# A change to a kernel

A Trainium2 kernel in Tile. Each change is traced through the code before it is run; then its result is given, and at the end why.

## The inputs

From the reference program:

~~~python
D_MODEL = 1024
BATCH = 1
SEQ = 512
DEPTH = 2
GRID_W = 64
CTX_LEN = 256
D_FF = 4 * D_MODEL
N_MOD = 6
MLA_HEADS = 8
QK_NOPE = 64
QK_ROPE = 32
QK_DIM = QK_NOPE + QK_ROPE
V_DIM = 64
MLA_WIDTH = MLA_HEADS * V_DIM
Q_LORA = 256
KV_LORA = 128
AXIS_DIM = QK_ROPE // 2
ROPE_THETA = 10000.0
Q_BLOCK = 128
SM_SCALE = 1.0 / math.sqrt(QK_DIM)
CONF_WIDTH = 256
CONF_K = 31
SC_WIDTH = 256
SC_K = 3
MIX_WIDTH = MLA_WIDTH + CONF_WIDTH + SC_WIDTH
Q_END = Q_LORA
KV_START = Q_END
KV_END = KV_START + KV_LORA
ROPE_END = KV_END + QK_ROPE
CONF_END = ROPE_END + 2 * CONF_WIDTH
IN_WIDTH = CONF_END + 3 * SC_WIDTH
EPS = 1e-6
DEPTH_2 = 1
HEAD_DIM = 64
ROPE_DIMS = HEAD_DIM // 4
ROPE_THETA_2 = 500000.0
NORM_EPS = 1e-6
NEG_INF = -1e30
NSA_HEADS = 8
NSA_KV_GROUPS = 2
NSA_Q_PER_KV = NSA_HEADS // NSA_KV_GROUPS
CMP_BLOCK = 32
CMP_STRIDE = 16
CMP_HIDDEN = 256
SLC_BLOCK = 64
SLC_TOPN = 16
FORCE_SCORE = 1e3
WIN = 512
NSA_QBLOCK = 64
DIL_PATTERNS = ((128, 1), (512, 4), (2048, 16))
def setup_inputs(seed=0):
    out = dict(first_inputs(seed))
    for name, value in second_inputs(seed + 1).items():
        if name != "x":
            out[name + "_2"] = value
    return out
def setup_inputs(seed=0):
    import zlib
    import numpy as np
    out = dict(_drawn_inputs(seed))
    spreads = {}
    factors = {'g_q': 4.124,
     'conf_dw_b': 3.534,
     'conf_ln_b': 4.733,
     'norm1_g_2': 4.546,
     'nsa_q_norm_2': 8.0,
     'nsa_k_norm_2': 8.0,
     'cmp_pe_k_2': 6.522,
     'dil_q_norm_2': 8.0,
     'dil_k_norm_2': 8.0,
     'cmp_pe_v_2': 6.922,
     'norm2_g_2': 8.0}
    for name, (base, spread) in spreads.items():
        noise = np.random.default_rng([zlib.crc32(name.encode()), seed]).standard_normal(out[name].shape)
        drawn = base * np.exp(spread * noise) if base else spread * noise
        out[name] = __import__('jax').numpy.asarray(drawn.astype(out[name].dtype))
    for name, factor in factors.items():
        out[name] = (out[name] * factor).astype(out[name].dtype)
    return out
~~~

## The kernel

This version passes the check below. Parts that the changes do not touch are left out, as marked.

~~~python
import numpy as np
import concourse.bass as bass
import concourse.tile as tile
from concourse import mybir
F32 = mybir.dt.float32
F32R = mybir.dt.float32r
BF16 = mybir.dt.bfloat16
I32 = mybir.dt.int32
AF = mybir.ActivationFunctionType
OP = mybir.AluOpType
AX = mybir.AxisListType
PSUM = bass.MemoryType.PSUM
D, S, SC, T = 1024, 512, 256, 768
NK = 8
EPS = 1e-6
# ... lines 16 to 21 left out
VOFF = {}
# ... lines 23 to 26 left out
        _o += _c
for _n, _c in (("c", 16), ("norm1_g_2", 8), ("norm2_g_2", 8), ("hn", 10), ("pe", 32)):
    VOFF[_n] = (_o, _c)
    _o += _c
NV = _o
# ... lines 32 to 38 stand in the diff
NWH = 3
NG2 = 32
GATE_AT = {"p": 1, ("c", 0): 1, ("c", 2): 1} | {("n",) + x: 1 for x in ((0, 1), (0, 3), (1, 2), (2, 0), (2, 3), (3, 2))} | {("d", jp, qb): 1 for jp in range(2) for qb in range(4) if jp + qb < 4}
NGA = 6
PQ_AT = (10, 10, 11, 12, 13)
# ... lines 44 to 62 left out
CN_P = (2, 3)
# ... lines 64 to 66 left out
AN_P = (3, 5)
# ... lines 68 to 76 left out
NTB = S // TBW
# ... lines 78 to 88 left out
def axial_tables():
    f = np.float32
    row = np.repeat(np.arange(8), 64).astype(f)
    col = np.tile(np.arange(64), 8).astype(f)
    inv = (1.0 / (f(10000.0) ** (np.arange(0, 16, 2, dtype=f) / f(16)))).astype(f)
    ar, ac = row[:, None] * inv, col[:, None] * inv
# ... lines 95 to 98 left out
    c[:, SC:] = np.cos(ang).T
    s[:, SC:] = (np.sin(ang) * sgn).T
    tq = np.concatenate([np.ones((64, T), f), c, s], 0)
    tk = np.concatenate([c, s, np.zeros((64, T), f)], 0)
    return tq, tk
def pack(inp):
    i = {k: np.asarray(v) for k, v in inp.items()}
    o = {}
    o["xT"] = i["x"][0].T.reshape(8, 128, S)
    o["cT"] = i["ctx"][0].T.reshape(8, 128, SC)
# ... lines 109 to 120 left out
    vec.append(np.tile(np.concatenate(hn, 0).T, (2, 1)))
# ... lines 122 to 149 left out
    tq, tk = axial_tables()
# ... lines 151 to 173 left out
def pack2(i, o):
# ... lines 175 to 209 left out
    c, s = rope2_tables(np.arange(S))
# ... lines 211 to 231 left out
class K:
    def __init__(self, tc, a, out):
        self.tc, self.nc, self.a, self.out = tc, tc.nc, a, out
        self.es = __import__("contextlib").ExitStack()
        self.cp = self.es.enter_context(tc.tile_pool(name="cp", bufs=1))
        self.ps = self.es.enter_context(tc.tile_pool(name="ps", bufs=4, space=PSUM))
# ... lines 238 to 243 stand in the diff
        self.n += 1
        return f"{s}_{self.n}"
    def acc(self):
        return self.ps.tile([128, 1024], F32, tag="a", name=self.nm("a"), bufs=2)
    def acc1(self):
        return self.ps.tile([128, 512], F32, tag="b", name=self.nm("b"), bufs=4)
    def t(self, tag, shape, dt=F32, bufs=None, pool=None):
        if pool is None and 512 < shape[-1] <= T + 4:
            return self.sp.tile([128, T + 4], dt, tag="g", name=self.nm(tag), bufs=NG)[:, :shape[-1]]
        return (pool or self.sp).tile(shape, dt, tag=tag, name=self.nm(tag), bufs=bufs)
    def split(self, raw, shape):
        nc = self.nc
        hi = self.t("wh", shape, F32R, NWH, self.wp)
        lo = self.t("wl", shape, F32R, NWH, self.wp)
        nc.scalar.copy(hi, raw)
        nc.vector.tensor_tensor(lo, raw, hi, op=OP.subtract)
        return hi, lo
    def wunit(self, ap, shape=(128, 8, 128)):
        raw = self.t("raw", list(shape), F32, NRAW, self.wp)
        self.nc.sync.dma_start(out=raw, in_=ap)
        return self.split(raw, list(shape))
    def take(self, key, hold=False):
        if not self.ready:
            self.ready.append((self.plan[0][0], self.plan.popleft()[1]()))
        k, w = self.ready.popleft()
        assert k == key, (k, key)
        self.held += hold
        while self.plan and len(self.ready) + self.held + (not hold) < NWH:
            self.ready.append((self.plan[0][0], self.plan.popleft()[1]()))
# ... lines 273 to 289 left out
    def ct(self, tag, w):
        return self.t("PTq", [128, 512], F32, 6)[:, :w]
    def rstd(self, mean_ps, n, t=None):
        nc = self.nc
        v, y = (t(x, n) if t else self.t(x, [128, T])[:, :n] for x in ("rs_v", "rs_y"))
        nc.scalar.activation(y, mean_ps, AF.Abs_reciprocal_sqrt, bias=self.eps)
        nc.scalar.activation(v, y, AF.Square)
        nc.vector.scalar_tensor_tensor(v, mean_ps, EPS, v, op0=OP.add, op1=OP.mult)
        nc.vector.scalar_tensor_tensor(y, v, 3.0, y, op0=OP.subtract, op1=OP.mult)
        return y
# ... lines 300 to 302 left out
    def cols_rstd(self, p, n):
        nc = self.nc
        m = n // 128
        x, y, h, u = (self.t("rc", [128, 8], bufs=16)[:, :m] for _ in range(4))
        nc.vector.tensor_scalar(x, p[:, :m], EPS, None, op0=OP.add)
        nc.vector.tensor_scalar(y.bitcast(I32), x.bitcast(I32), -0.5, 1597463007.0, op0=OP.mult, op1=OP.add)
        nc.vector.tensor_tensor(h, y, y, op=OP.mult)
        nc.vector.tensor_tensor(h, h, x, op=OP.mult)
        nc.vector.scalar_tensor_tensor(y, h, 3.0, y, op0=OP.subtract, op1=OP.mult)
        nc.vector.scalar_tensor_tensor(h, y, CUB[0] / 4, y, op0=OP.mult, op1=OP.mult)
        nc.vector.tensor_tensor(h, h, x, op=OP.mult)
        nc.vector.scalar_tensor_tensor(u, h, CUB[1], h, op0=OP.subtract, op1=OP.mult)
# ... lines 315 to 344 left out
    def sumsq_add(self, acc, c, n, dst=None):
# ... lines 346 to 350 left out
        nc.vector.tensor_tensor(acc, acc, s, op=OP.add)
        return acc
    def setup(self):
# ... lines 354 to 372 left out
        self.eps = cp.tile([128, 1], F32, name="eps")
        nc.gpsimd.memset(self.eps, EPS)
        self.load_xc()
        self.x = [cp.tile([128, S], F32, name=f"x{k}") for k in range(8)]
        for k in range(8):
            nc.sync.dma_start(out=self.x[k][:, :256], in_=a["xT"][k, :, :256])
        o, _ = VOFF["c"]
# ... lines 380 to 382 left out
    def load_xc(self):
        self.xc = []
        for i in range(0, 8, 3):
            t = self.t("xc", [128, T])
            for k in range(i, min(i + 3, 8)):
                c = t[:, (k - i) * SC:(k - i) * SC + SC]
                self.nc.sync.dma_start(out=c, in_=self.a["cT"][k])
                self.xc.append(c)
    def xa(self, k, c0, c1):
        return self.xc[k][:, c0:c1] if c1 <= SC else self.x[k][:, c0 - SC:c1 - SC]
    def pipe(self, tasks):
        live, now = [], 0
        end = object()
        def go(g):
            n = next(g, end)
            if n is not end:
                live.append((now + n, g))
        for t in tasks:
# ... lines 401 to 405 left out
            for _, x in due:
                go(x)
        while live:
            now = min(d for d, _ in live)
            due, live[:] = [x for x in live if x[0] <= now], [x for x in live if x[0] > now]
            for _, x in due:
# ... lines 412 to 416 left out
                return
            n -= 1
    def g(self, l, name):
        o, c = VOFF[(l, name)] if l is not None else VOFF[name]
        return self.vecn[:, o:o + c]
# ... lines 422 to 433 stand in the diff
        return r
    def mod_group(self, l, g, ws):
        nc = self.nc
        p = self.acc1()
# ... lines 438 to 444 stand in the diff
            nc.tensor.transpose(q[:, c * 128:c * 128 + 128], row[:, c * 128:c * 128 + 128], self.eye)
        m = self.mod[l][:, 2 * g:2 * g + 2, :]
        nc.vector.tensor_reduce(m, q.rearrange("p (c j r) -> p c r j", c=2, j=4)[:, :, 0:2, :], axis=AX.X, op=OP.add)
        b = self.v(l, "b_mod")[:, 2 * g:2 * g + 2]
        nc.vector.tensor_tensor(m, m, b[:, :, None].to_broadcast([128, 2, 2]), op=OP.add)
    def mods(self, todo):
        def step(i):
            ws = self.mw or self.mod_load(*todo[i])
            self.mod_group(*todo[i], ws)
            self.mw = self.mod_load(*todo[i + 1]) if i + 1 < len(todo) else None
        return [lambda i=i: step(i) for i in range(len(todo))]
    def tick(self, upto=1000):
        if self.fq and self.nfq < upto:
            self.nfq += 1
            self.fq.popleft()()
    def mod_fold(self, l, j, gname, plus_one, k0, k1):
        r = self.cp.tile([128, k1 - k0, 2], F32, name=self.nm("mf"))
        g = self.g(l, gname)[:, k0:k1, None].to_broadcast([128, k1 - k0, 2])
        m = self.mod[l][:, 8 * j + k0:8 * j + k1, :]
        if plus_one:
            self.nc.vector.scalar_tensor_tensor(r, m, 1.0, g, op0=OP.add, op1=OP.mult)
# ... lines 466 to 468 left out
    def fold(self, l, j, gname, plus_one, k):
        key = l, j, k // 2
        if key not in self.folds:
            self.folds[key] = self.mod_fold(l, j, gname, plus_one, k // 2 * 2, k // 2 * 2 + 2)
        return self.folds[key][:, k % 2]
    def hbuf(self):
        return (self.t("hh", [128, T], F32R), self.t("hl", [128, T], F32R))
    def pieces(self, r):
        return [(s, max(r[0], a), min(r[1], b)) for s, a, b in ((1, 0, SC), (0, SC, T)) if r[0] < b and r[1] > a]
    def prenorm(self, l, j, gname, mean, hs, rg):
        nc = self.nc
        x0, x1 = rg
        if RT_M:
            y = self.cols_rstd(mean, x1 - x0)
            yield
            r = self.spread(mean, y, x1 - x0, self.ct if KEEP else None)
        else:
            r = self.rstd(mean, x1 - x0, self.ct)
        sh = self.mod[l][:, 8 * j:8 * j + 8, :]
        for k in range(8):
            gs = self.fold(l, j + 1, gname, True, k)
            t = self.ct("pn_t", x1 - x0)
            for s, a, b in self.pieces(rg):
                hi, lo = hs[k][0][:, a:b], hs[k][1][:, a:b]
                u = t[:, a - x0:b - x0]
                nc.vector.scalar_tensor_tensor(u, self.xa(k, a, b), gs[:, s:s + 1], r[:, a - x0:b - x0], op0=OP.mult, op1=OP.mult)
                nc.scalar.activation(hi, u, AF.Identity, bias=sh[:, k, s:s + 1])
                nc.vector.scalar_tensor_tensor(lo, u, sh[:, k, s:s + 1], hi, op0=OP.add, op1=OP.subtract)
            yield
    def chain(self, l, j, gname, Y, ssq, nxt, hs, rg):
        nc = self.nc
        x0, x1 = rg
        w = x1 - x0
        r = yield from self.rstd_of(ssq, w, 1024, RT_C, self.ct, KEEP)
        mean = None
        for k in range(8):
            t = self.ct("pn_t", w)
            mg = self.fold(l, j, gname, False, k)
            nc.vector.tensor_tensor(t, Y[k][:, x0:x1], r, op=OP.mult)
            for s, a, b in self.pieces(rg):
                x = self.xa(k, a, b)
                nc.vector.scalar_tensor_tensor(x, t[:, a - x0:b - x0], mg[:, s:s + 1], x, op0=OP.mult, op1=OP.add)
            mean = self.meansq_x(mean, k, rg, nxt)
            yield
# ... lines 513 to 519 stand in the diff
        w = x1 - x0
        s = self.ct("sqt", w)
        for _, a, b in self.pieces(rg):
            nc.scalar.activation(s[:, a - x0:b - x0], self.xa(k, a, b), AF.Square)
        if k == 0:
# ... lines 525 to 530 left out
    def lin(self, ap, hs, R, w=None, ks=None):
# ... lines 532 to 545 left out
        for p, (x0, x1) in zip(self.lin(None, hs, R, self.take(u[0])), R):
            u[1](p, x0, x1)
    def stagger(self, units, hs, stages, n, upto):
        ws = []
        for i, u in enumerate(units):
            ws.append(self.take(u[0], i + 1 < len(units)))
        for i, stage in enumerate(stages):
            for j, rg in stage:
                units[j][1](self.lin(None, hs, [rg], ws[j])[0], *rg)
# ... lines 555 to 559 left out
    def start(self, units, hs):
        rg = ALL[0]
# ... lines 562 to 564 left out
        ps = [p[:, :512], p[:, 512:], self.acc()[:, :512]]
        for i in range(4):
# ... lines 567 to 570 left out
            else:
                mean = None
                for k in range(8):
                    mean = self.meansq_x(mean, k, ALL[1])
                self.bg.append(self.prenorm(0, 0, "g_pre_mix", mean, hs, ALL[1]))
# ... lines 576 to 580 left out
        for u, p in zip(units, ps):
            u[1](p, *rg)
# ... lines 583 to 585 left out
    def to_hilo(self, src, n, dst=None):
        hi, lo = dst or (self.t("hi", [128, T], F32R)[:, :n], self.t("lo", [128, T], F32R)[:, :n])
        self.nc.scalar.copy(hi, src)
        self.nc.vector.tensor_tensor(lo, src, hi, op=OP.subtract)
        return hi, lo
# ... lines 591 to 594 left out
    def layer(self, l, hs):
        nc, a = self.nc, self.a
        last = l == 1
        RS = LAT if last else ALL
        R = [(SC, T)] if last else ALL
        c0 = R[0][0]
        n = T - c0
        C = slice(c0, T)
        streams = [p for rg in R for p in ([(0, SC, T)] if last else [(1, 0, SC), (0, SC, T)])][:1 if last else 2]
        gb = self.g(l, "g_branch")
        ms = [None] * 8
        U, CV, sgs = [], [], {}
        wc = self.g(l, "conf_dw_w")
        bc = self.v(l, "conf_dw_b")
        def conf_g(j):
# ... lines 610 to 616 stand in the diff
            CV.append(self.t("cv", [128, T]))
            sg = sgs.pop(j)
            def out(p, x0, x1):
                for s, b, e in self.pieces((x0, x1)):
                    o = 15 if s else 45
                    nc.vector.scalar_tensor_tensor(u[:, b + o:e + o], sg[:, b:e], 1.0, p[:, b - x0:e - x0], op0=OP.add, op1=OP.mult)
            return ("win", l, 5 + 2 * j), out
        todo = [(tap, j) for j in range(2) for tap in range(31)]
        def conv(m):
            for tap, j in todo[:m]:
                wt = wc[:, j * 31 + tap:j * 31 + tap + 1]
                for s, x0, x1 in streams:
                    o0 = tap + (0 if s else 30)
                    src = U[j][:, x0 + o0:x1 + o0]
                    if tap == 0:
                        nc.vector.tensor_scalar(CV[j][:, x0:x1], src, wt, bc[:, j:j + 1], op0=OP.mult, op1=OP.add)
                    else:
                        nc.vector.scalar_tensor_tensor(CV[j][:, x0:x1], src, wt, CV[j][:, x0:x1], op0=OP.mult, op1=OP.add)
            del todo[:m]
        def conf_norm():
            conv(62)
            for x0, x1 in R:
# ... lines 639 to 642 left out
                for j in range(2):
                    nc.vector.tensor_tensor(CV[j][:, x0:x1], CV[j][:, x0:x1], p, op=OP.subtract)
            sq = self.sumsq([c[:, C] for c in CV], n)
            yield CN_Y
            r = yield from self.rstd_of(sq, n, 256, RT_L, wait=RW_L)
            yield CN_Z
            for j in range(2):
                nc.vector.tensor_tensor(CV[j][:, C], CV[j][:, C], r, op=OP.mult)
                nc.scalar.activation(CV[j][:, C], CV[j][:, C], AF.Silu, scale=self.g(l, "conf_ln_g")[:, j:j + 1],
                                     bias=self.v(l, "conf_ln_b")[:, j:j + 1])
            yield CN_Z
            sq = self.sumsq([c[:, C] for c in CV], n)
            yield CN_Y
            yield from branch_norm(CV, sq, 4)
        def branch_norm(src, sq, k0):
            r = yield from self.rstd_of(sq, n, 256, RT_L, wait=RW_L)
# ... lines 659 to 662 left out
        SCV = []
        ws = self.v(l, "sc_dw_w")
        def sc_c(j):
            cg = sgs[j] = self.t("sg", [128, T])
            self.unit((("win", l, 8 + 3 * j), lambda p, x0, x1: nc.scalar.copy(cg[:, x0:x1], p)), hs, R)
            conv(NCONV)
        def sc_h(j):
            cg = sgs.pop(j)
            u = self.t("su", [128, T + 4])
            for e in (slice(0, 1), slice(SC + 1, SC + 3), slice(T + 3, T + 4)):
# ... lines 673 to 679 left out
            for tap in range(3):
                wt = ws[:, j * 3 + tap:j * 3 + tap + 1]
                for s, x0, x1 in streams:
# ... lines 683 to 686 left out
                    else:
                        nc.vector.scalar_tensor_tensor(cv[:, x0:x1], src, wt, cv[:, x0:x1], op0=OP.mult, op1=OP.add)
            SCV.append(cv)
# ... lines 690 to 694 left out
        def sc_norm():
            sq = self.sumsq([c[:, C] for c in SCV], n)
            yield 2
            yield from branch_norm(SCV, sq, 6)
        ckv, qh, KT, QT, V = [], [], [], {}, []
        kv = {}
        def kv_u():
            z = kv["z"] = self.t("zkv", [128, T])
            return ("win", l, 0), lambda p, x0, x1: nc.scalar.copy(z[:, x0:x1], p)
        def kr_u():
            tk = self.t("tk", [128, T])
            self.late = lambda: nc.gpsimd.dma_start(out=tk, in_=a["tk"])
            if last:
# ... lines 708 to 710 left out
        def kv_norm():
            sq = self.sumsq_add(None, kv["z"], T)
            yield 1
            r = yield from self.rstd_of(sq, T, 128, RT_L, wait=RW_L)
            ckv.extend(self.normed_hilo(kv["z"], r, self.g(l, "g_kv"), T))
        def kr_rows():
            kr = self.to_hilo(kv["r"], T)
            yield 1
            for i in range(4):
                KT.append((self.t("kh", [128, T], F32R), self.t("kl", [128, T], F32R)))
            for x0, x1 in ALL:
# ... lines 722 to 724 left out
                h, lo = KT[0]
                nc.scalar.copy(h[64:128, x0:x1], p[64:128])
                nc.vector.tensor_tensor(lo[64:128, x0:x1], p[64:128], h[64:128, x0:x1], op=OP.subtract)
            for i in range(1, 4):
                for e in range(2):
                    (nc.vector.tensor_copy if e else nc.scalar.copy)(KT[i][e][64:128, :], KT[0][e][64:128, :])
        zq = []
        def q_unit(j):
            z = self.t("zq", [128, T])
            self.unit((("win", l, 2 + j), lambda p, x0, x1: nc.scalar.copy(z[:, x0:x1], p)), hs, R)
            zq.append(z[:, C])
            conv(NCONV)
            if j == 1:
                sq = self.sumsq(zq, n)
                yield 1
                r = yield from self.rstd_of(sq, n, 256, RT_L, wait=RW_L)
                gq = self.g(l, "g_q")
                for i in range(2):
                    b = self.hbuf()
                    self.normed_hilo(zq[i], r, gq[:, i:i + 1], n, [x[:, C] for x in b])
                    qh.append(b)
# ... lines 746 to 755 stand in the diff
            self.mm3([p], (ckv[0][:, cs], ckv[1][:, cs]), [wt["v"]], True, True)
            for i in range(4):
                (nc.vector.tensor_copy if i % 2 else nc.scalar.copy)(V[i][:, c, :], p[:, i * 128:i * 128 + 128])
        def k_head(h):
            kh, kl = KT[h % 4]
# ... lines 761 to 765 left out
            for x0, x1 in ALL:
                p = self.acc1()[:, :x1 - x0]
                self.mm3([p], (w[0][:, h, :], w[1][:, h, :]), [(ckv[0][:, x0:x1], ckv[1][:, x0:x1])], True, True)
                nc.scalar.copy(kh[0:64, x0:x1], p[0:64])
                nc.vector.tensor_tensor(kl[0:64, x0:x1], p[0:64], kh[0:64, x0:x1], op=OP.subtract)
        def q_head(h):
# ... lines 772 to 775 left out
            for x0, x1 in R:
# ... lines 777 to 780 left out
                nc.vector.tensor_tensor(t[:, x0:x1], p, self.tq[:, x0:x1], op=OP.mult)
# ... lines 782 to 786 left out
        def att(i, c):
            nk = SC if c < 2 else T
# ... lines 789 to 796 left out
            for e in range(2):
                h = 2 * i + e
                segs = [(0, SC)] if c < 2 else ALL
# ... lines 800 to 802 left out
                nc.vector.reduce_max(mx[:, 0:1], ps[e], axis=AX.X)
                nc.vector.tensor_scalar(mx[:, 1:2], mx[:, 0:1], -SM, None, op0=OP.mult)
                P = self.t("P", [128, T])[:, :nk]
                nc.scalar.activation(P, ps[e], AF.Exp, bias=mx[:, 1:2], scale=SM, accum_out=mx[:, 2:3])
                nc.vector.reciprocal(mx[:, 3:4], mx[:, 2:3])
                nc.vector.tensor_scalar(P, P, mx[:, 3:4], None, op0=OP.mult)
                Ps.append(P)
# ... lines 810 to 812 left out
            for b0 in range(0, len(blocks), 4):
# ... lines 814 to 816 left out
                dst = self.t("PTq", [128, 512], bufs=6)
                nc.scalar.copy(dst, p)
# ... lines 819 to 823 left out
            for e in range(2):
                pr = slice(64 * e, 64 * e + 64)
                for kc in range(nkb):
                    nc.tensor.matmul(o[pr, c % 2 * 128:c % 2 * 128 + 128], V[i][:, kc, pr], PT[e * nkb + kc],
                                     start=kc == 0, stop=kc == nkb - 1, tile_position=(0, 64 * e))
            if c % 2:
                if i not in ATT:
                    ATT[i] = self.t("att", [128, T])
                nc.scalar.copy(ATT[i][:, c * 128 - 128:c * 128 + 128], po.pop((i, c // 2)))
            for rg in RS:
                if c * 128 + 128 == rg[1]:
                    sqa[rg] = self.sumsq_add(sqa.get(rg), ATT[i][:, rg[0]:rg[1]], rg[1] - rg[0])
        def att_norm(rg):
            x0, x1 = rg
            r = yield from self.rstd_of(sqa[rg], x1 - x0, 512, RT_A, wait=RW_A)
# ... lines 839 to 844 left out
        Y, sq = [], {}
        def wo_unit(i, k):
            rg = RS[i]
            x0, x1 = rg
            if i == 0:
                Y.append(self.t("y", [128, T]))
            p = self.lin(None, ms, [rg], self.take(("wo", l, i, k)), [4, 5, 6, 7, 0, 1, 2, 3])
            nc.scalar.copy(Y[k][:, x0:x1], p[0])
            sq[rg] = self.sumsq_add(sq.get(rg), Y[k][:, x0:x1], x1 - x0)
        def post(rg):
            self.bg.append(self.chain(l, 2, "g_post_mix", Y, sq[rg], (l, 3, "g_pre_mlp"), ms, rg))
        L = lambda f, *x: lambda: f(*x)
# ... lines 857 to 859 left out
        def nop():
            pass
        if last:
# ... lines 863 to 872 left out
        side = {(0, 3): sc_norm, CN_P: conf_norm, AN_P: L(att_norm, RS[0])}
        for i in range(4):
            proj = [L(f, 2 * i + 2 + e) for e in range(2) for f in (k_head, q_head)] if i < 3 else [nop] * 4
            for c in range(2, 6) if last else range(6):
                tasks += [L(att, i, c), proj[c - 2] if c > 1 else nop, L(conv, NCA), side.get((i, c), tick)]
# ... lines 878 to 884 left out
        if not last:
# ... lines 886 to 889 left out
            wo_unit(1, k)
            self.adv(2)
        for _ in range(TK_P):
            self.tick(40)
        self.adv()
        post(RS[1])
        self.adv(ADV_P)
        hs = ms
        Y2 = [self.t("y", [128, T]) for _ in range(8)]
        sq2 = {}
        def w1_unit(u):
            hl = self.hbuf()
            def out(p, x0, x1):
                t = self.t("pn_t", [128, T])
                nc.vector.tensor_scalar(t[:, x0:x1], p, 0.0, None, op0=OP.max)
                nc.vector.tensor_tensor(t[:, x0:x1], t[:, x0:x1], p, op=OP.mult)
                self.to_hilo(t[:, x0:x1], x1 - x0, [h[:, x0:x1] for h in hl])
# ... lines 907 to 912 stand in the diff
                self.stagger(us, hs, [[(j, rg) for j in range(len(us))] for rg in RS], STN, TK_B[l])
            for u in range(len(hid), 4):
                self.unit(w1_unit(4 * g + u), hs, R)
                if g < 6:
                    self.tick(TK_M[l])
            if g == 7:
                hs = None if last else [self.hbuf() for _ in range(8)]
            for RR in [R] if g < 7 else [[r] for r in (RS if last else [(512, T), (256, 512), (0, 256)])]:
                for dd in range(4):
                    w = self.take(("w2", l, g, dd))
                    for e in range(2):
                        d = 2 * dd + e
                        p = self.lin(None, hid, RR, (w[0][:, e::2, :], w[1][:, e::2, :]))
                        for q, rg in zip(p, RR):
                            x0, x1 = rg
                            y = Y2[d][:, x0:x1]
                            if g == 0:
                                nc.scalar.copy(y, q)
                            else:
                                nc.vector.tensor_tensor(y, y, q, op=OP.add)
                            if g == 7:
                                if not sq2:
                                    sq2["t"] = self.t("ssq", [128, T])
                                sq2[rg] = self.sumsq_add(sq2.get(rg), y, x1 - x0, sq2["t"][:, x0:x1])
                        self.adv(ADV_D)
                if g == 7:
                    rg = RR[0]
                    self.adv()
                    self.bg.append(self.chain(l, 5, "g_post_mlp", Y2, sq2[rg], None if last else (1, 0, "g_pre_mix"), hs, rg))
                    self.adv(ADV_G)
        self.adv(1000 if last else ADV_GL)
        return hs
    def g2(self, tag="g2", w=S, dt=F32):
        return self.p2.tile([128, S], dt, tag="g2", name=self.nm(tag), bufs=self.ng2)[:, :w]
    def hilo2(self, src, w=S):
        hi, lo = self.g2("hi", w, F32R), self.g2("lo", w, F32R)
# ... lines 949 to 975 stand in the diff
        nk = len(hs)
        for k in range(nk):
            self.mm3([p], (w[0][:, k, :], w[1][:, k, :]), [hs[k]], k == 0, k == nk - 1)
        return p
    def cc(self, n):
        a, b = C2OFF[n]
        return self.c2[:, a:b]
    def stackq(self, out, z, e, w=slice(0, S)):
        r, u = slice(64 * e, 64 * e + 64), slice(64 - 64 * e, 128 - 64 * e)
        self.nc.scalar.copy(out[r], z[r, w])
        self.nc.vector.tensor_tensor(out[u], z[r, w], out[r], op=OP.subtract)
    def stackk(self, z):
        r = [self.g2("zd") for _ in range(2)]
# ... lines 989 to 1004 left out
    def lin2k(self, key, hs, wide=False):
        w = self.take(key)
        p = self.acc()[:, :S] if wide else self.acc1()
# ... lines 1008 to 1011 left out
    def block2(self):
        nc, a = self.nc, self.a
        X = self.x
        L = lambda f, *x: lambda: f(*x)
        self.plan_block2()
# ... lines 1017 to 1023 stand in the diff
            self.alt = not self.alt
            src = self.lin2k(("win2", j), hs, self.alt)
            yield from rope_stages(src, gi, S, "c", "s", done)
        def rope_stages(src, gi, n, ct, st, done):
            z, sq = self.g2("z", n), self.g2("sq", n)
            nc.scalar.copy(z, src)
            nc.scalar.activation(sq, z, AF.Square)
# ... lines 1031 to 1037 stand in the diff
            nc.tensor.matmul(p, self.cc("perm"), z, start=True, stop=True)
            t = self.g2("t", n)
            nc.vector.tensor_tensor(t, p, self.cc(st), op=OP.mult)
            nc.vector.tensor_tensor(z, z, self.cc(ct), op=OP.mult)
            nc.vector.tensor_tensor(z, z, t, op=OP.add)
            g = done(z)
            if g:
                yield from g
# ... lines 1046 to 1055 left out
        def spill(name):
            def done(z):
                Z[name] = dp.tile([128, S], F32, name=f"sp_{name}")
                nc.gpsimd.dma_start(out=Z[name], in_=z)
            return done
        V = [self.p2.tile([128, 1024], F32, name=f"V2_{c}") for c in range(4)]
        gate = []
        def gates():
            p = self.lin2k(("wg2",), hs)
            z = self.g2("z")
# ... lines 1066 to 1074 left out
        def v_unit(part, c):
# ... lines 1076 to 1082 left out
            (nc.scalar.copy if c % 2 else nc.vector.tensor_copy)(V[c][:, part * 256:part * 256 + 256], p)
            if c == 3:
                self.held -= 1
        o_pe, _ = VOFF["pe"]
        ZZ, cmp = {}, {}
        def cmp_in(n):
            p = self.lin2k(("win2", 6 + n), hs)
            pe = self.vec[:, o_pe + 16 * n:o_pe + 16 * n + 16]
            zb = self.g2("zb")
            nc.vector.tensor_copy(zb, p)
            for g in range(2):
                zz, zs = self.g2("zz"), self.g2("zs")
                nc.gpsimd.dma_start(out=zs[0:64], in_=zb[64 * g:64 * g + 64])
                nc.gpsimd.dma_start(out=zs[64:128, 0:S - 16], in_=zb[64 * g:64 * g + 64, 16:S])
                nc.gpsimd.memset(zs[64:128, S - 16:S], 0.0)
                nc.vector.tensor_tensor(zz.rearrange("p (c l) -> p c l", l=16), zs.rearrange("p (c l) -> p c l", l=16),
                                        pe[:, None, :].to_broadcast([128, 32, 16]), op=OP.add)
# ... lines 1100 to 1212 left out
        def nsa(i, qb):
# ... lines 1214 to 1243 left out
            for g in range(2):
                row = slice(64 * g, 64 * g + 64)
# ... lines 1246 to 1265 left out
        def dil_q(jp, g, hf):
# ... lines 1267 to 1271 left out
            hi, lo = self.g2("qhi", S, F32R), self.g2("qlo", S, F32R)
# ... lines 1273 to 1281 left out
        def dil(jp, qb):
# ... lines 1283 to 1323 left out
            for e in range(2):
                row = slice(64 * e, 64 * e + 64)
# ... lines 1326 to 1331 left out
        def merge_gate(j):
            t = self.g2("mg")
            nc.scalar.copy(t, self.lin2k(("win2", 20 + j), hs))
            spill(f"mg{j}")(t)
        def merge_load(j):
            t = self.g2("mg")
# ... lines 1338 to 1341 left out
        def up(i, d):
# ... lines 1343 to 1345 left out
            else:
                nc.vector.tensor_tensor(s1[d], s1[d], p, op=OP.mult)
                nc.vector.tensor_tensor(M[d], M[d], s1[d], op=OP.add)
                M[d] = self.hilo2(M[d])
        def nop():
            pass
# ... lines 1352 to 1360 left out
        for j in DIL_ORDER:
            jp, g, c = (j - 8) // 6, (j - 8) % 6 // 2, (j - 8) % 2
            dil_u.append(L(rope_unit, j, 4 + 3 * c + g, spill(("dk" if c else "dq", jp, g))))
        gates_ = [L(merge_gate, j - 20) for j in GATE_ORDER]
        def fill(spot):
            return [gates_.pop(0) for _ in range(GATE_AT.get(spot, 0))] or [nop]
# ... lines 1367 to 1370 left out
        for at, t in zip(PQ_AT, pq):
            dil_u.insert(at, t)
        tasks += dil_u
        for i in range(4):
            for qb in range(4):
                if qb == 2 and i < 3:
                    tasks += [L(lambda i, qb: (pad(i + 1), (yield from nsa(i, qb))), i, qb)]
# ... lines 1378 to 1380 left out
        at = {}
# ... lines 1382 to 1388 left out
        assert not gates_
        self.pipe(tasks)
        YH.extend(self.hilo2(YN[i]) for i in range(4))
        for d in range(8):
            M.append(merge_load(2 * d))
# ... lines 1394 to 1399 left out
        for d in range(8):
            p = self.lin2k(("wo2", d), M)
            nc.vector.tensor_tensor(X[d], X[d], p, op=OP.add)
            sq = self.g2("sq")
            nc.scalar.activation(sq, X[d], AF.Square)
# ... lines 1405 to 1411 stand in the diff
        iota = self.p2.tile([128, 128], F32, name="iota")
        i0, i1 = C2OFF["iota"]
        nc.gpsimd.dma_start(out=iota, in_=a["cst2"][:, i0:i1])
        skr = self.p2.tile([128, 256], F32, name="skr")
        nc.sync.dma_start(out=skr, in_=a["skb"])
        sk = (self.p2.tile([128, 256], F32R, name="skh"), self.p2.tile([128, 256], F32R, name="skl"))
        nc.scalar.copy(sk[0], skr)
        nc.vector.tensor_tensor(sk[1], skr, sk[0], op=OP.subtract)
        dp = self.es.enter_context(self.tc.tile_pool(name="dp", bufs=1, space=bass.MemoryType.DRAM))
        G = dp.tile([NTB, 128, 128, TBW], F32, name="G")
        rg = self.es.enter_context(self.tc.tile_pool(name="rg", bufs=1))
        fr = self.es.enter_context(__import__("contextlib").ExitStack())
        rt = fr.enter_context(self.tc.tile_pool(name="rt", bufs=1))
        SCO = {}
        for h in range(8):
            p = self.lin2(a["wpq"][h], hs)
            q = self.g2("q")
            nc.scalar.copy(q, p)
# ... lines 1430 to 1434 left out
            for b in range(4):
                if h % 2 == 0:
                    SCO[b, h // 2] = self.t("sco", [128, 512], F32, 16, rt)
                nc.scalar.copy(SCO[b, h // 2][:, 256 * (h % 2):256 * (h % 2) + 256], p[:, 256 * b:256 * b + 256])
        ET = [rt.tile([128, S], F32, name=n) for n in ("e1T", "e2T", "gT")]
        GT = [rt.tile([128, S], F32R, name=n) for n in ("ghT", "glT")]
# ... lines 1441 to 1451 left out
        def route(b):
# ... lines 1453 to 1461 left out
            while i < 16:
# ... lines 1463 to 1465 left out
                nc.vector.tensor_tensor(dst, v[:, :, 0, i:i + n, None].to_broadcast([128, 8, n, w]),
                                        v[:, :, 1, None, 0:w].to_broadcast([128, 8, n, w]), op=OP.add)
# ... lines 1468 to 1476 left out
            nc.vector.tensor_tensor(gz, sc, sc[:, :, 0:1].to_broadcast([128, 8, 16]), op=OP.subtract)
            nc.scalar.activation(gz, gz, AF.Exp)
            nc.vector.tensor_reduce(gs[:, :, 0], gz, axis=AX.X, op=OP.add)
# ... lines 1480 to 1514 left out
        def weights(tb, share):
            gst = self.t("gst", [128, 128, TBW], bufs=2, pool=rt)
            for t8 in range(0, TBW, 4):
# ... lines 1518 to 1536 left out
                lo = self.t("glo", [128, 4, 128], bufs=1, pool=rt)
                nc.scalar.copy(lo, q[:, :, 1])
                nc.vector.tensor_tensor(gst[:, :, t8:t8 + 4].rearrange("p e t -> p t e"), q[:, :, 0], lo, op=OP.add)
# ... lines 1540 to 1559 left out
        def up(e, ahead):
            p = self.lin2(a["pu"][e], hs)
            ga = self.t("ga", [128, S], bufs=NGA, pool=rg)
            nc.scalar.activation(ga, p, AF.Gelu_apprx_tanh)
            if ahead:
                GA[e] = dp.tile([128, S], F32, name=f"GA{e}")
# ... lines 1566 to 1575 left out
        fr.close()
        rb = self.es.enter_context(self.tc.tile_pool(name="rb", bufs=1))
        for g in range(16):
# ... lines 1579 to 1582 left out
            for e in range(8):
                if 8 * g + e in GA:
                    ga = self.t("ga", [128, S], bufs=NGA, pool=rg)
# ... lines 1586 to 1590 left out
                hi = self.t("hid", [128, S], F32R, 18, rb)
                lo = self.t("hid", [128, S], F32R, 18, rb)
                nc.scalar.copy(hi, ga)
                nc.vector.tensor_tensor(lo, ga, hi, op=OP.subtract)
                hid.append((hi, lo))
            for d in range(8):
                p = self.lin2(a["pv"][g, d], hid)
                nc.vector.tensor_tensor(X[d], X[d], p, op=OP.add)
    def build(self, upto=None):
        nc = self.nc
        deque = __import__("collections").deque
# ... lines 1602 to 1608 stand in the diff
        hs = [self.hbuf() for _ in range(8)]
        mean = None
        for k in range(8):
            mean = self.meansq_x(mean, k, ALL[0])
        slots = {2: (("cu", T + 60, 2), ("cu", T + 60, 2), ("mg", T, None)), 6: (("mraw", T, 3),) * 3, 3: (("PTq", 512, 6),) * 4}
        load = lambda g: self.mod_load(0, g, slots.get(g, (("mg", T, None),) * 3))
        ws = {g: load(g) for g in (0, 4)}
        norm = self.prenorm(0, 0, "g_pre_mix", mean, hs, ALL[0])
# ... lines 1617 to 1625 left out
            next(norm)
        self.feed = feed
        self.fq.extend(self.mods([(0, g) for g in range(8, 24)] + [(1, g) for g in range(24)]))
        hs = self.layer(0, hs)
        if upto != "l0":
# ... lines 1631 to 1637 stand in the diff
            hs = self.block2()
            s2.close()
        if upto is None:
            self.p2 = self.es.enter_context(self.tc.tile_pool(name="p3", bufs=1))
            self.ng2 = 4
# ... lines 1643 to 1645 left out
        self.es.close()
def kernel(**inputs):
    import concourse.bacc as _bacc
    from concourse.bass_utils import run_bass_kernel_spmd as _run
# ... lines 1650 to 1652 left out
    for n, a in packed.items():
        arrays[f"in_{n}_dram"] = a
        aps[n] = nc.dram_tensor(f"in_{n}_dram", a.shape, mybir.dt.from_np(a.dtype), kind="ExternalInput").ap()
    out = nc.dram_tensor("out_0_dram", (8, 128, S), F32, kind="ExternalOutput").ap()
# ... lines 1657 to 1660 left out
    return np.ascontiguousarray(y.reshape(D, S).T)[None]
~~~

## The check

Each version is built for the chip and then run in the instruction-level simulator with its race detector on. The run must end, and the outputs must be finite and agree with the reference within bounds. A version can fail by a data race, a semaphore race, a deadlock, NaN or inf, wrong values, a read of memory that it has not written, or a refusal by the build. The simulator fills memory that was never written with NaN and refuses most reads of bytes that still belong to an earlier tile. Tile gives a tile its slot at its first write; tiles of one tag take their slots in the order in which the code first writes them, while other ready work may be reordered; a deadlock over slots is found when the kernel is built.

## Change 1, to the kernel above

~~~diff
--- before.py
+++ after.py
@@ -32,7 +32,7 @@
 _s = np.float32(0.375 ** 0.5)
 _a = np.float32(_s * 10 / 3)
 CUB = float(_s), float(_a), float(np.float32(1 - float(_s) ** 2 + float(_a) * float(_s)))
-NG = 37
+NG = 33
 ALL = [(0, 512), (512, 768)]
 LAT = [(256, 512), (512, 768)]
 NRAW = 3
@@ -238,6 +238,8 @@
         self.wp = self.es.enter_context(tc.tile_pool(name="wp", bufs=3))
         self.s1 = self.es.enter_context(__import__("contextlib").ExitStack())
         self.sp = self.s1.enter_context(tc.tile_pool(name="sp", bufs=2))
+        self.s0 = __import__("contextlib").ExitStack()
+        self.sq = self.s0.enter_context(tc.tile_pool(name="sq", bufs=2, side="right"))
         self.n = 0
         self.alt = False
     def nm(self, s):
@@ -422,12 +424,13 @@
     def v(self, l, name):
         o, c = VOFF[(l, name)] if l is not None else VOFF[name]
         return self.vec[:, o:o + c]
-    def mod_load(self, l, g, tags=(("mraw", T, 3),) * 3):
+    def mod_load(self, l, g, tags=(("mraw", 768, 3),) * 3):
         r = []
         k = 0
         for tag, w, bufs in tags:
             n = min(w // 256, 8 - k)
-            w = self.t(tag, [128, w], bufs=bufs, pool=self.sp if bufs else None)[:, :256 * n].rearrange("p (k n) -> p k n", n=256)
+            pool = None if not bufs else self.sp if tag == "PTq" else self.sq
+            w = self.t(tag, [128, w], bufs=bufs, pool=pool)[:, :256 * n].rearrange("p (k n) -> p k n", n=256)
             self.nc.sync.dma_start(out=w, in_=self.a["wmod"][l, g, :, k:k + n])
             r += [w[:, j] for j in range(n)]
             k += n
@@ -438,7 +441,7 @@
         for k in range(8):
             j = 32 * (k % 4)
             nc.tensor.matmul(p[j:j + 32, 0:256], self.cs[:, k, :], ws[k], start=k < 4, stop=k >= 4, tile_position=(0, j))
-        row = self.t("mrow", [128, 256], bufs=1)
+        row = self.t("mrow", [128, 256], bufs=1, pool=self.sq)
         nc.scalar.copy(row, p[:, :256])
         q = p[:, 256:]
         for c in range(2):
@@ -513,7 +516,7 @@
         if nxt:
             yield from self.prenorm(*nxt, mean, hs, rg)
         else:
-            self.mean[rg] = mean
+            yield from self.norm2("norm1_g_2", self.x, mean, (x0 - SC, x1 - SC), self.hs2, self.ct)
     def meansq_x(self, p, k, rg, nxt=True):
         nc = self.nc
         x0, x1 = rg
@@ -610,7 +613,7 @@
             sg = sgs[j] = self.t("sg", [128, T])
             return ("win", l, 4 + 2 * j), lambda p, x0, x1: nc.scalar.activation(sg[:, x0:x1], p, AF.Tanh, scale=0.5)
         def conf_a(j):
-            u = self.t("cu", [128, T + 60], bufs=2)
+            u = self.t("cu", [128, T + 60], bufs=2, pool=self.sq)
             for e in (slice(0, 15), slice(SC + 15, SC + 45), slice(T + 45, T + 60)):
                 nc.gpsimd.memset(u[:, e], 0.0)
             U.append(u)
@@ -746,10 +749,10 @@
         wt = {}
         def v_load():
             wt["v"] = self.take(("wv", l))
-            self.tq = self.t("tq", [128, T])
+            self.tq = self.t("tq", [128, T], bufs=1, pool=self.sq)
             nc.gpsimd.dma_start(out=self.tq, in_=a["tq"])
             for _ in range(4):
-                V.append(self.t("V", [128, T]).rearrange("p (c v) -> p c v", c=6))
+                V.append(self.t("V", [128, T], bufs=4, pool=self.sq).rearrange("p (c v) -> p c v", c=6))
         def v_unit(c):
             p = self.acc1()
             cs = slice(c * 128, c * 128 + 128)
@@ -907,6 +910,11 @@
             hid.append(hl)
             return ("w1", l, u), out
         for g in range(8):
+            if last and g == 6:
+                assert not self.fq
+                self.s0.close()
+                self.hp = self.es.enter_context(self.tc.tile_pool(name="hp", bufs=1, side="right"))
+                self.hs2 = self.hs_tiles()
             hid = []
             if g == 0:
                 us = [w1_unit(u) for u in range(3)]
@@ -949,27 +957,20 @@
         self.nc.scalar.copy(hi, src)
         self.nc.vector.tensor_tensor(lo, src, hi, op=OP.subtract)
         return hi, lo
-    def rstd2(self, mean_ps, n):
+    def hs_tiles(self):
+        return [[self.hp.tile([128, S], F32R, tag="hs", name=self.nm("hs"), bufs=16) for _ in range(2)] for _ in range(8)]
+    def norm2(self, gname, X, mean, rg, hs, t):
         nc = self.nc
-        v, y = self.g2("rv", n), self.g2("ry", n)
-        nc.scalar.activation(y, mean_ps, AF.Abs_reciprocal_sqrt, bias=self.eps)
-        nc.scalar.activation(v, y, AF.Square)
-        nc.vector.scalar_tensor_tensor(v, mean_ps, EPS, v, op0=OP.add, op1=OP.mult)
-        nc.vector.scalar_tensor_tensor(y, v, 3.0, y, op0=OP.subtract, op1=OP.mult)
-        return y
-    def norm2(self, gname, X, mean):
-        nc = self.nc
+        x0, x1 = rg
         g = self.g(None, gname)
-        hs = [[self.hp.tile([128, S], F32R, tag="hs", name=self.nm("hs"), bufs=16) for _ in range(2)] for _ in range(8)]
-        for (x0, x1), m in mean.items():
-            r = self.rstd2(m, x1 - x0)
-            for k in range(8):
-                t = self.g2("t", x1 - x0)
-                hi, lo = (h[:, x0:x1] for h in hs[k])
-                nc.vector.scalar_tensor_tensor(t, X[k][:, x0:x1], g[:, k:k + 1], r, op0=OP.mult, op1=OP.mult)
-                nc.scalar.copy(hi, t)
-                nc.vector.tensor_tensor(lo, t, hi, op=OP.subtract)
-        return hs
+        r = self.rstd(mean, x1 - x0, t)
+        for k in range(8):
+            y = t("t", x1 - x0)
+            hi, lo = (h[:, x0:x1] for h in hs[k])
+            nc.vector.scalar_tensor_tensor(y, X[k][:, x0:x1], g[:, k:k + 1], r, op0=OP.mult, op1=OP.mult)
+            nc.scalar.copy(hi, y)
+            nc.vector.tensor_tensor(lo, y, hi, op=OP.subtract)
+            yield
     def lin2(self, ap, hs, shape=(128, 8, 128)):
         w = self.wunit(ap, shape)
         p = self.acc1()
@@ -1017,7 +1018,7 @@
         dp = self.s2.enter_context(self.tc.tile_pool(name="db", bufs=1, space=bass.MemoryType.DRAM))
         self.c2 = self.p2.tile([128, NC2], F32, name="c2")
         nc.gpsimd.dma_start(out=self.c2, in_=a["cst2"][:, :NC2])
-        hs = self.norm2("norm1_g_2", X, {(x0 - SC, x1 - SC): m for (x0, x1), m in self.mean.items()})
+        hs = self.hs2
         Z = {}
         o_hn, _ = VOFF["hn"]
         def rope_unit(j, gi, done):
@@ -1031,7 +1032,7 @@
             yield 1
             p = self.acc1()[:, :n]
             nc.tensor.matmul(p, self.cc("bdo"), sq, start=True, stop=True)
-            r = self.rstd2(p, n)
+            r = self.rstd(p, n, self.g2)
             nc.vector.scalar_tensor_tensor(z, z, self.vecn[:, o_hn + gi:o_hn + gi + 1], r, op0=OP.mult, op1=OP.mult)
             yield 1
             p = self.acc1()[:, :n]
@@ -1405,7 +1406,10 @@
             if d == 0:
                 mean = self.acc()[:, :S]
             nc.tensor.matmul(mean, self.ones[1024], sq, start=d == 0, stop=d == 7)
-        return self.norm2("norm2_g_2", X, {(0, S): mean})
+        hs = self.hs_tiles()
+        for _ in self.norm2("norm2_g_2", X, mean, (0, S), hs, self.g2):
+            pass
+        return hs
     def peer(self, hs):
         nc, a = self.nc, self.a
         X = self.x
@@ -1602,7 +1606,7 @@
         self.setup()
         self.fq, self.bg, self.mw, self.nfq = deque(), deque(), None, 0
         self.plan, self.ready, self.held = deque(), deque(), 0
-        self.folds, self.mean = {}, {}
+        self.folds = {}
         self.plan_layer(0)
         self.plan_layer(1)
         self.mod = [self.cp.tile([128, 48, 2], F32, name=f"mod{l}") for l in range(2)]
@@ -1631,7 +1635,6 @@
             self.layer(1, hs)
         self.s1.close()
         if upto in (None, "b2"):
-            self.hp = self.es.enter_context(self.tc.tile_pool(name="hp", bufs=1))
             s2 = self.s2 = self.es.enter_context(__import__("contextlib").ExitStack())
             self.p2 = s2.enter_context(self.tc.tile_pool(name="p2", bufs=1))
             self.ng2 = NG2
~~~

### Trace

1. The diff, hunk by hunk.
 - `NG` goes from 37 to 33: the slot count of tag "g" in `sp`.
 - A new pool `sq` with `side="right"` sits on its own stack `s0`.
 - `mod_load`: "mraw" and "cu" go to `sq`, "PTq" stays in `sp`, and "mg" (bufs None) stays in "g".
 - `mrow` moves to `sq`.
 - `chain` with no `nxt` runs `norm2` into `self.hs2` instead of storing the mean.
 - `conf_a`: "cu" moves to `sq`.
 - `v_load`: `tq` (bufs 1) and four `V` (bufs 4) move from "g" to `sq`.
 - MLP loop: at `last and g == 6`, `s0` closes and `hp` opens on the right, with 16 tiles [128, 512].
 - `rstd2` is dropped. `norm2` becomes a generator taking `rg`, `hs` and `t`, and `hs_tiles` is new.
 - `block2`: `hs = self.hs2`; `rope_stages` calls `self.rstd(p, n, self.g2)`.
 - The end of `block2` drains the generator. `self.mean` and the later opening of `hp` go.

2. Names and operands. `rstd(mean_ps, n, t)` calls `t(x, n)`. `self.g2(tag, w)` and `self.ct(tag, w)` both take that form. The arithmetic equals the removed `rstd2`: `Abs_reciprocal_sqrt`, `Square`, then two `scalar_tensor_tensor`. The result lacks the factor -1/2 in both forms, so the gain's convention is unchanged. ScalarE and VectorE read the mean in PSUM, one PSUM input per VectorE instruction, which the Trainium skill's PSUM page allows. These operands close.

3. Is `self.hs2` written before `block2` reads it? Layer 1 is `last`, so `RS` = (256, 512), (512, 768). The chain passes `(x0 - SC, x1 - SC)`, that is (0, 256) and (256, 512). In `norm2`, `X[k][:, x0:x1]` is `self.x[k]`, indexed the same way as `xa(k, a, b)`. The two ranges cover all 512 columns of both tiles of each of 8 pairs. `self.adv(1000 if last else ADV_GL)` drains the background queue at the end of the layer. All columns have a writer.

4. Does `s0.close()` at `g == 6` of layer 1 come while `sq` tiles are still needed? `V`, `tq` and "cu" belong to mixing, traced earlier in the layer. The mod groups tick only for `g < 6` in the printed loop, and `assert not self.fq` guards the remainder. Whether the queue is empty depends on counts such as `TK_M` that are left out. Tile's dependency tracking orders reuse of the memory. No fault is shown here.

5. Space. `sq` holds mraw 3 × 3072 = 9216, mrow 1024, cu 2 × 3328 = 6656 (3312 padded to a multiple of 32), tq 3072 and V 4 × 3072 = 12288: 32256 bytes. The first, second and third of these were already in `sp` under their own tags, since 828 exceeds T + 4, mraw passed a pool and mrow is 256 wide. So the growth is 15360 for tq and V, less 4 × 3104 = 12416 from "g" (3088 padded to a multiple of 32): +2944 bytes. `hp` is 16 × 2048 = 32768, 512 above `sq`. The full total cannot be formed from the printed lines.

6. Tag "g" lost 4 slots while 5 tiles left it during attention. Is attention the only peak? `t` sends every tile with `512 < shape[-1] <= T + 4` and no pool to "g", so MLP tiles use it too, when neither `V` nor `tq` is live. Count the MLP of layer 0:
 - `load_xc`: i = 0, 3, 6, three tiles [128, T]. Layer 0's final chain still updates them through `xa` for the context range, so they are live: 3.
 - `hs = ms`: eight hi/lo pairs, whose columns run to T because `prenorm` writes `hs[k][0][:, a:b]` over both ranges. Every `w1` unit through g = 7 reads them: 16. The lines filling `ms` are left out, but these widths and `hbuf` place them in "g".
 - `Y2`: eight tiles [128, T], first written at g = 0 and accumulated until the chain after g = 7: 8.
 - `w1_unit`: `hl = self.hbuf()`, two per unit, four units per g: 8.
 - `t = self.t("pn_t", [128, T])` inside `out`: 1.
 That is 36 tiles, which 37 slots hold and 33 do not.

7. Does lazy allocation save g = 0? Before the `w2` pass the live tiles are 3 + 16 + 8 = 27, with `t` released after each unit. `Y2[0..5]` take slots 28 to 33. `Y2[6]` finds none, but the PE can write d = 6 and d = 7 to PSUM if two accumulators are available; then all reads of `hid` are done and 8 slots come back. So the first trip may get through, and the question moves to g = 1.

8. g = 1 by hand. Live on entry: 3 + 16 + 8 = 27, leaving 6 free.
 - Unit 0: `t`, then `hi` and `lo`. After `lo` has read `t`, `t` is released; 29 remain held.
 - Unit 1: likewise, 31 held.
 - Unit 2: `t` takes slot 32. `to_hilo` writes `hi` into slot 33. `lo` is written by `nc.vector.tensor_tensor(lo, src, hi, ...)` and needs a 34th slot.
 `t` cannot be released before that very instruction reads it. The range loop runs `out` twice per unit, but the first range already needs both tiles.

9. Can any other release arrive? The `hid` tiles are released only after `self.lin(None, hid, RR, ...)`, which sums over all four pairs, so it needs unit 3, after unit 2 in code order. `ms` is read by unit 3 and later g. `Y2` is read by `tensor_tensor(y, y, q)` after that `w2`. `xc` waits for the final chain. The earlier background chain of layer 0 needs slots from "PTq" through `ct`, not "g", and releasing its mixing `Y` tiles only restores the count of 27 already used here. So every holder waits, directly or through the chain, on `lo`. This is a cycle over slots.

10. Layer 1 has no live `xc` after mixing's last use, so its sum would be 16 + 8 + 8 + 1 = 33, but layer 0 comes first. The middle trips g = 2 to 6 of layer 0 have the same 27 held, and g = 7 adds `ssq` and the new `hs`.

11. Weighing. The normalisation rewrite and the pool hand-over show no fault. Four slots were removed from "g" as though attention set its peak, yet the layer-0 MLP needs 36 at once with no `V` or `tq` among them. This is independent of scheduling order, and a deadlock over slots is found during the build. A space refusal is possible from the added bytes but not shown. The forecast is a slot deadlock.

Verdict before the run: it deadlocks (chance of passing: 8 in 100).

### Result

The version deadlocked.

~~~text
DeadlockException: Deadlock detected!
Tile hl_994_5357 (needed by I-5418, InstTensorTensor from kernel.py::592) is waiting for a slot of tag 'g' of pool 'sp' (bufs=33); all of that tag's slots are held by hh_383_2263, hh_397_2317, hh_650_3477, hh_654_3496, hh_686_3637, hh_689_3643, hh_698_3670, hh_702_3692, hh_966_5179, hh_980_5268, hh_993_5356, hl_384_2264, hl_398_2318, hl_651_3478, hl_655_3497, hl_687_3638, hl_690_3644, hl_699_3671, hl_703_3693, hl_967_5180, hl_981_5269, pn_t_1000_5414, xc_763_4015, xc_764_4019, xc_765_4023, y_859_4504, y_860_4505, y_861_4506, y_862_4507, y_863_4508, y_864_4509, y_865_4510, y_866_4511.
Tile mraw_1559_9402 (needed by I-9403, InstDMACopy from kernel.py::434) is waiting for a slot of tag 'mraw' of pool 'sq' (bufs=3); all of that tag's slots are held by mraw_1004_5439, mraw_1005_5441, mraw_1006_5443.
Tile wh_1022_5575 (needed by I-5577, InstTensorCopy from kernel.py::260) is waiting for a slot of tag 'wh' of pool 'wp' (bufs=3); all of that tag's slots are held by wh_1010_5449, wh_1016_5514, wh_996_5360.
Tile raw_1041_5758 (needed by I-5759, InstDMACopy from kernel.py::265) is waiting for a slot of tag 'raw' of pool 'wp' (bufs=3); all of that tag's slots are held by raw_1021_5573, raw_1027_5634, raw_1033_5695.
Tile b_1025_5580 (needed by I-5582, InstMatmult from kernel.py::291) is waiting for a slot of tag 'b' of pool 'ps' (bufs=4); all of that tag's slots are held by b_1018_5518, b_1019_5519, b_1024_5579, b_999_5365.
Tile a_1026_5607 (needed by I-5608, InstMatmult from kernel.py::291) is waiting for a slot of tag 'a' of pool 'ps' (bufs=2); all of that tag's slots are held by a_1012_5453, a_1020_5546.
If the tiles on a line above must be live at the same time, raise bufs= for their tag or give some of them another tag.
  line 1660, in kernel: with tile.TileContext(nc) as tc:
~~~

## Trying a fix

Steps 6 to 9 found this: the message's 33 holders in 'g' are 3 xc, 8 y, 16 hh/hl of ms, 5 of hid and one pn_t; hl_994_5357 is the sixth. Repair: layer 0's MLP needs the four dead `V` slots in `sq`, saving space over `NG`.

~~~diff
--- before.py
+++ after.py
@@ -899,5 +899,5 @@
         self.adv(ADV_P)
         hs = ms
-        Y2 = [self.t("y", [128, T]) for _ in range(8)]
+        Y2 = [self.t("y", [128, T]) if last or k > 3 else self.t("V", [128, T], bufs=4, pool=self.sq) for k in range(8)]
         sq2 = {}
         def w1_unit(u):
~~~

Layer 0 middle trips now need 3 + 16 + 4 + 8 + 1 = 32 of 33 slots, and its MLP again has 37 places. Layer 1 needs exactly 33 and keeps `Y2` out of `sq`, which closes at g = 6. Its `V` waits for the final chain of layer 0, likely traced earlier. No bytes are added. Risks are that exact 33, the unseen queue count behind `assert not self.fq`, and the space for `hp`. Chance of passing: 69 in 100.

The patched version passed the check.

The pass confirms the slot count, the empty `fq` at `s0.close()` and the space for `hp`; the patched version was not run on a chip. The patch cures the fault. "Needs the four" overstates: 36 against 33 lacks three slots. It gives up some independence: layer 1's `V` tiles wait for the last reads of `Y2[0..3]`. The lines that order those reads against layer 1's `v_load` are left out, so that this wait closes no cycle rests on the pass. A larger `NG` is another place, at a cost in space.

## Why change 1 failed

Tiles that must be live together need a slot each, and an instruction that reads one tile and writes another needs both at once. The rule comes from the message: every slot of the tag is held. Before the change `NG = 37` covered the 36 tiles of layer 0's MLP. The moved `tq` and `V` are not live then, so moving them lowered nothing at this peak.

On a chip. The build stops while the instructions are being ordered, so no program exists and nothing reaches a chip.

The trace in hindsight. The forecast was right, and step 8 decided it: its count of the third unit at g = 1 is what the run reported.

Step 6 placed `ms` in "g" although its filling lines are left out; the older `hh` and `hl` holders confirm it. Step 7 guessed that g = 0 gets through; all eight `y` tiles holding slots agree. Step 9 relied on the body of `lin`, which is left out. The patched version's pass settles the open doubts of steps 4 and 5, the empty `fq` and the 2944 bytes of growth.

To carry over. When a change lowers `bufs` of a shared tag because some tiles moved to another pool, recount the tiles live in every phase that uses the tag, including phases where the moved tiles were already dead.
